# Hybrid attention and state-space block with a Winograd-style feed-forward layer

A Trainium2 kernel in Tile, and a series of changes to it. Each change is traced through the code, then its result is given.

The first phase walks `pieces` of weight chunks: `issue_dma` loads a chunk into one of three "raw" slots, `issue_split` makes a high and a low float32r part on the scalar and vector engines, and the tensor engine sums three products per block. Generators for attention heads, convolutions and the state-space part are advanced between pieces, and `presum` meanwhile stores the sum of blocks 21 and 22 of some later groups to DRAM. The second phase walks `items`, seven Winograd products P1 to P7 for each of 68 weight groups, in printed orders such as `ENTRY` and `CYCLE`. `step_slot` issues loads, the sums "s1" to "s4" and the splits a few slots ahead of the product that uses them. Tile's dependency tracking and the slot counts of "rawa" (4), "rawb" (2) and the PSUM tag "s" (2) order the engines.

## The inputs

The reference program's inputs, by name, type and shape:

~~~text
x: float32 [1, 512, 2048]
norm1_w: float32 [1, 2048]
w_in: float32 [1, 2048, 5648]
q_norm_w: float32 [1, 128]
k_norm_w: float32 [1, 128]
ssm_conv_w: float32 [1, 4, 1536]
ssm_conv_b: float32 [1, 1536]
dt_bias: float32 [1, 16]
a_log: float32 [1, 16]
d_skip: float32 [1, 16]
ssm_norm_w: float32 [1, 1024]
w_out: float32 [1, 2048, 2048]
norm2_w: float32 [1, 2048]
w_up: float32 [1, 2048, 11264]
ffn_conv_w: float32 [1, 3, 11264]
ffn_conv_b: float32 [1, 11264]
w_down: float32 [1, 5632, 2048]
~~~

## The kernel

This version passes the check below. Parts that the changes do not touch are left out, as marked.

~~~python
import math
from contextlib import ExitStack
import concourse.bass as bass
import concourse.tile as tile
from concourse import mybir
from concourse._compat import with_exitstack
import concourse._compat as _compat
def _warn_once_fixed(msg, *args, **kwargs):
    kwargs.pop("level", None)
    pass
_compat.warn_once_per_call_stack = _warn_once_fixed
_compat.log.warn_once_per_call_stack = _warn_once_fixed
try:
    import concourse.bass as _b
    _b.log.warn_once_per_call_stack = _warn_once_fixed
except Exception:
    pass
F32 = mybir.dt.float32
F32R = mybir.dt.float32r
BF = mybir.dt.bfloat16
AF = mybir.ActivationFunctionType
OP = mybir.AluOpType
AX = mybir.AxisListType
D = 2048
S = 512
NK = D // 128
DH = 128
NH = 8
FF = 5632
NF = FF // 128
EPS = 1e-6
NEG = -1e30
# ... lines 33 to 37 left out
NPC = _n
_PC["fcw"], _PC["fcb"], NPF = 0, 264, 352
OT = [x for j in range(8) for x in (j, j + 8)]
PASSES = [(0, 7), (7, 8), (15, 7)]
KT1, KT3, K11, KT2, K21, K22, KT4 = range(7)
PLACE = [4, 5, 0, 6, 2, 3, 7]
KIND = {"P5": KT1, "P7": KT3, "P1": K11, "P6": KT2, "P2": K21, "P3": K22, "P4": KT4}
def plan():
    L = []
    def fm(c0):
        L.extend(("fm", c0, h) for h in range(2))
    XB = 4096
    L.extend(("wide", XB, k) for k in range(0, NK, 2))
    fm(XB + 1024), fm(XB + 1280)
    L.extend(("z0", h, k) for h in range(2) for k in range(0, NK, 2))
    def pair(p):
        h = 2 * p
        fm(h * DH), fm(1024 + h * DH), fm(h * DH + DH)
        L.extend(("v", p, k) for k in range(0, NK, 4))
        fm(1024 + h * DH + DH)
    pair(0), pair(1)
    for i in range(4):
        fm(XB + 512 + i * 128)
    fm(XB + 1024 + 128), fm(XB + 1280 + 128)
    L.extend(("wide", 3072 + 512, k) for k in range(0, NK, 2))
    pair(2), pair(3)
    return L
OK_ORDER = list(range(8, 16)) + list(range(8))
def layout(x, norm1_w, w_in, q_norm_w, k_norm_w, ssm_conv_w, ssm_conv_b, dt_bias, a_log,
           d_skip, ssm_norm_w, w_out, norm2_w, w_up, ffn_conv_w, ffn_conv_b, w_down):
    import numpy as np
    c = np.ascontiguousarray
    xT = c(x[0].T.reshape(NK, 128, S))
    W = w_in[0].reshape(NK, 128, -1)
    def pack(blk):
        return blk.transpose(1, 0, 2).reshape(128, -1)
    wi, wz = [], []
    for kind, a, k in plan():
        if kind == "fm":
            wi.append(pack(W[k * 8:k * 8 + 8, :, a:a + 128]))
        elif kind == "wide":
            wi.append(pack(W[k:k + 2, :, a:a + 512]))
        elif kind == "v":
            wi.append(pack(W[k:k + 4, :, 2048 + a * 256:2048 + a * 256 + 256]))
        else:
            blk = W[k:k + 2]
            if a == 0:
                blk = np.concatenate([blk[:, :, 3072:3072 + 248], blk[:, :, 5632:5648]], axis=2)
            else:
                blk = blk[:, :, 3072 + 248:3072 + 512]
            wz.append(pack(blk))
    wi, wz = c(np.stack(wi)), c(np.stack(wz))
    Wo = w_out[0].reshape(NK, 128, NK, 128)
    first = [np.concatenate([Wo[OK_ORDER[k:k + 2], :, t] for t in OT[:4]], axis=2) for k in range(0, NK, 2)]
    wo = c(np.stack([pack(f) for f in first]
                    + [pack(Wo[OK_ORDER[k:k + 8], :, t]) for t in OT[4:] for k in (0, 8)]))
    Wu = w_up[0].reshape(2, 8, 128, 2, FF // 128, 128)
# ... lines 95 to 99 left out
    def put(name, arr, pp=pp):
        pp[:, _PC[name]:_PC[name] + arr.shape[1]] = arr
# ... lines 102 to 113 left out
class Paced:
    def __init__(self, eng, key, clk):
        self.eng, self.key, self.clk = eng, key, clk
# ... lines 117 to 133 left out
    def __getattr__(self, name):
        fn = getattr(self.eng, name)
        def call(out, *args, **kw):
            c = self.clk
            t = c[self.key]
            if c["last"][0] != self.key and self.key != "pe":
                t = max(t, c["last"][1])
            c[self.key] = t + self.cost(name, out, args)
            c["last"] = (self.key, c[self.key])
            return fn(out, *args, **kw)
        return call
@with_exitstack
def body(ctx, tc, xT, wi, wz, wo, wu, wd0, wd1, wd2, pp, pf, outT, dbg={}):
    nc = tc.nc
    clk = {"pe": 0.0, "act": 0.0, "dve": 0.0, "pool": 0.0, "last": ("pe", 0.0)}
    V, A_, T, G = (Paced(e, k, clk) for e, k in
                   ((nc.vector, "dve"), (nc.scalar, "act"), (nc.tensor, "pe"), (nc.gpsimd, "pool")))
    spaces = iter(range(100))
    consts = ctx.enter_context(tc.tile_pool(name="consts", bufs=1))
    pstack = ExitStack()
    psum = pstack.enter_context(tc.tile_pool(name="psum", bufs=4, space=bass.MemoryType.PSUM))
    dram = ctx.enter_context(tc.tile_pool(name="scratch", bufs=1, space=bass.MemoryType.DRAM))
    ab, cw, work, pre = ExitStack(), ExitStack(), ExitStack(), ExitStack()
    wpool = ab.enter_context(tc.tile_pool(name="w", bufs=3))
    def space(pool, n):
        pool.tile([128, n // 4], F32, name="space%d" % next(spaces), bufs=1)
    abp = ab.enter_context(tc.tile_pool(name="ab", bufs=1))
    cpool = cw.enter_context(tc.tile_pool(name="c", bufs=1, side="right"))
    wk = work.enter_context(tc.tile_pool(name="work", bufs=1, side="right"))
    ctx.enter_context(tc.manual_schedule())
    def acc_tile():
        return psum.tile([128, 512], F32, name="acc", bufs=5)
    def sm_tile():
        return psum.tile([128, 512], F32, name="sm", bufs=3)
    RW = 1024
    WT, BEHIND_256 = 640, 112
    BEHIND = 2.5
    pieces = []
    raw_q = []
    state = {"dma": 0, "split": 0}
    def add_chunk(src, width, cuts, uses):
        ci = len(raw_q)
        raw_q.append((src, width))
        o = 0
        for w, u in zip(cuts, uses):
            pieces.append((ci, o, w, u))
            o += w
    raws, his, ready = {}, {}, {}
    def issue_dma(upto):
        while state["dma"] <= min(upto, len(raw_q) - 1):
            ci = state["dma"]
            src, width = raw_q[ci]
            r = wpool.tile([128, RW], F32, name="raw")
            if ci == 0:
                nc.sync.dma_start(r[:, :512], src[:, :512])
                nc.sync.dma_start(r[:, 512:width], src[:, 512:])
            else:
                nc.sync.dma_start(r[:, :width], src)
            raws[ci] = r
            state["dma"] += 1
    def issue_split(upto):
        while state["split"] <= min(upto, len(pieces) - 1):
            i = state["split"]
            ci, o, w, _ = pieces[i]
            issue_dma(ci)
            c = getattr(pieces[i][3], "at", 0)
            h = wpool.tile([128, WT], F32R, name="hi")[:, c:c + w]
            l = wpool.tile([128, WT], F32R, name="lo")[:, c:c + w]
            src = raws[ci][:, o:o + w]
            clk["last"] = ("pe", clk["pe"])
            A_.activation(h, src, AF.Copy)
            V.tensor_tensor(l, src, h.bitcast(F32), op=OP.subtract)
            his[i] = (h, l)
            ready[i] = clk["dve"]
            state["split"] += 1
    def dump(n, ap):
        if n in dbg:
            nc.sync.dma_start(dbg[n], ap)
    A = [abp.tile([128, S], F32R, name=f"A{k}") for k in range(NK)]
    B = [abp.tile([128, S], F32R, name=f"B{k}") for k in range(NK)]
    C = [cpool.tile([128, S], F32, name=f"C{k}") for k in range(NK)]
    par = consts.tile([128, NPC], F32, name="par")
    identf = consts.tile([128, 128], F32, name="identf")
    identb = consts.tile([128, 128], BF, name="identb")
    tri = consts.tile([128, 128], F32, name="tri")
    ones = consts.tile([128, 128], F32, name="ones")
    maskb = consts.tile([128, 256], BF, name="maskb")
    rbc = consts.tile([128, S], F32, name="rbc")
    rstd = consts.tile([128, 4], F32, name="rstd")
    epsms = consts.tile([128, 4], F32, name="epsms")
    nhalf = consts.tile([128, 8], F32, name="nhalf")
    ebase = consts.tile([128, 1], F32, name="ebase")
    ea_log = consts.tile([128, 16], F32, name="ea_log")
    def pc(name, i=0, n=1):
        o = _PC[name] + i
        return (p2["par"] if name[0] == "f" else par)[:, o:o + n]
    def make_consts():
# ... lines 231 to 242 left out
        V.memset(maskb[:, 128:], NEG)
    def stat_mm(ssq, p=None):
        p = sm_tile() if p is None else p
        for t in range(4):
            T.matmul(p[:, t:t + 1], ssq[:, t * 128:(t + 1) * 128], ones[:, 0:1], start=True, stop=True)
        V.tensor_scalar(rstd, p[:, 0:4], 1.0 / D, EPS, op0=OP.mult, op1=OP.add)
    def stat_bc(p=None):
        p = sm_tile() if p is None else p
        for t in range(4):
            T.transpose(p[:, t * 128:(t + 1) * 128], rstd[:, t:t + 1].to_broadcast([128, 128]), identf)
        A_.activation(rbc, p, AF.Copy)
    def g_norm1(ssq):
        yield
        stat_mm(ssq)
        V.tensor_scalar(epsms, rstd, EPS, None, op0=OP.mult)
        G.tensor_tensor(rstd, rstd, nhalf[:, 0:4], op=OP.pow)
        G.tensor_tensor(ea_log, ebase.to_broadcast([128, 16]), pc("alog", 0, 16), op=OP.pow)
        yield
        stat_bc()
        st["n1"] = True
    def tmp():
        return wk.tile([128, 516], F32, name="t", bufs=5)
    u_t = wk.tile([128, 516], F32, name="u")
    st = {}
    gens = []
    def spawn(g, urgent=False):
        step([g, 0.0, urgent, 0])
    def step(e):
# ... lines 271 to 286 left out
        elif say == "later":
            e[2] = False
    def advance(force=False):
        for e in list(gens):
            e[3] += 1
            ready_ = clk["pe"] >= e[1]
            if force or (e[2] and (ready_ or e[3] > 1)) or \
                    (ready_ and max(clk["act"], clk["dve"]) < clk["pe"] + BEHIND):
                step(e)
    locks = set()
    def lock(n):
        while n in locks:
            yield
        locks.add(n)
    def ssm_group(g):
        return dict(xs=wk.tile([128, 4, 512], F32, name="xs"),
                    Bf=wk.tile([128, S], F32, name="Bf"), Bt=wk.tile([128, 4, 128], F32, name="Bt"),
                    Cf=wk.tile([128, S], F32, name="Cf"), sz=wk.tile([128, 4, 512], F32, name="sz"))
    def g_conv(acc, ci, sg, kind, fi):
        V.tensor_tensor(u_t[:, 3:515], acc, rbc, op=OP.mult)
        t = tmp()
# ... lines 308 to 326 left out
    dtr = wk.tile([128, 4, 16], F32, name="dtr")
    loga = wk.tile([128, 4, 16], F32, name="loga")
    def g_dt():
# ... lines 330 to 332 left out
        xde = wk.tile([128, 512], F32, name="xde")
# ... lines 334 to 351 left out
    def g_ssm(g, sg):
# ... lines 353 to 355 left out
        acs = wk.tile([128, 4, 8], F32, name="acs")
        ex = wk.tile([128, 3, 4, 8], F32, name="ex")
        la = wk.tile([128, 4, 8], F32, name="la")
# ... lines 359 to 369 left out
        h = wk.tile([128, 512], F32, name="h")
# ... lines 371 to 373 left out
        row = wk.tile([32, 128], F32, name="row")
        V.tensor_copy(row, pr[:32, :128])
        drow = dram.tile([4, 8, 128], F32, name="drow%d" % g)
# ... lines 377 to 386 left out
        for c in range(4):
            cs = slice(c * 128, (c + 1) * 128)
            E = [wk.tile([128, 4, 128], F32, name="E", bufs=2) for _ in range(2)]
# ... lines 390 to 399 left out
            xdt = wk.tile([128, 512], F32, name="xdt")
            xde = wk.tile([128, 512], F32, name="xde")
# ... lines 402 to 412 left out
            y = wk.tile([128, 512], F32, name="y")
# ... lines 414 to 432 left out
            ss = wk.tile([128, 1], F32, name="ss", bufs=2)
# ... lines 434 to 446 left out
    def g_q(acc, hd):
        qh = wk.tile([128, S], F32R, name="qh", bufs=2)
        ql = wk.tile([128, S], F32R, name="ql", bufs=2)
        A_.activation(qh, acc, AF.Copy, scale=pc("qw"))
        V.scalar_tensor_tensor(ql, acc, pc("qw"), qh.bitcast(F32), op0=OP.mult, op1=OP.subtract)
        sq = tmp()[:, :S]
        A_.activation(sq, acc, AF.Square)
        hd["q"] = (qh, ql)
        yield "soon"
        scq = wk.tile([128, 4], F32, name="scq", bufs=3)
        p = sm_tile()
        for t in range(4):
            T.matmul(p[:, t:t + 1], sq[:, t * 128:(t + 1) * 128], ones[:, 0:1], start=True, stop=True)
        V.scalar_tensor_tensor(scq, p[:, 0:4], 1.0 / DH, epsms, op0=OP.mult, op1=OP.add)
        G.tensor_tensor(scq, scq, nhalf[:, 0:4], op=OP.pow)
        V.tensor_scalar(scq, scq, DH ** -0.5, None, op0=OP.mult)
        hd["scq"] = scq
    def g_head(acc, hd):
        kt = wk.tile([128, S], F32, name="kt")
        A_.activation(kt, acc, AF.Copy, scale=pc("kw"))
        sq = tmp()[:, :S]
        A_.activation(sq, acc, AF.Square)
        yield "soon"
        rk = wk.tile([128, 4], F32, name="rk", bufs=2)
        p = sm_tile()
        for t in range(4):
            T.matmul(p[:, t:t + 1], sq[:, t * 128:(t + 1) * 128], ones[:, 0:1], start=True, stop=True)
        V.scalar_tensor_tensor(rk, p[:, 0:4], 1.0 / DH, epsms, op0=OP.mult, op1=OP.add)
        G.tensor_tensor(rk, rk, nhalf[:, 0:4], op=OP.pow)
        yield "later"
        yield from lock("kh")
        p = sm_tile()
        for t in range(4):
            T.transpose(p[:, t * 128:(t + 1) * 128], rk[:, t:t + 1].to_broadcast([128, 128]), identf)
        kh = wk.tile([128, S], F32R, name="kh")
        kl = wk.tile([128, S], F32R, name="kl")
        V.tensor_tensor(kt, kt, p, op=OP.mult)
        A_.activation(kh, kt, AF.Copy)
        V.tensor_tensor(kl, kt, kh.bitcast(F32), op=OP.subtract)
        qh, ql = hd["q"]
        for half in range(2):
            yield
            w = 256 * (half + 1)
            nb_ = half + 1
            Pt = [wk.tile([128, 512], F32, name="P", bufs=2) for _ in range(nb_)]
            def pv(i):
                return Pt[i][:, :w] if half else Pt[0][:, i * 256:(i + 1) * 256]
            ps = [sm_tile() for _ in range(nb_)]
            def sv(i):
                return ps[i][:, :w] if half else ps[0][:, i * 256:(i + 1) * 256]
            mx = wk.tile([128, 2], F32, name="mx", bufs=2)
            sm = wk.tile([128, 2], F32, name="sum", bufs=2)
            nb = wk.tile([128, 2], F32, name="nb", bufs=2)
# ... lines 500 to 522 left out
            ph = wk.tile([128, 4, 256], F32R, name="PTh")
            pl = wk.tile([128, 4, 256], F32R, name="PTl")
            for b2 in range(nb_):
                p = sm_tile()
                for b in range(2):
                    for i in range(2):
                        T.transpose(p[:, b * 256 + i * 128:b * 256 + (i + 1) * 128],
                                    pv(i)[:, (2 * b2 + b) * 128:(2 * b2 + b + 1) * 128], identf)
                hv = ph[:, 2 * b2:2 * b2 + 2, :].rearrange("p a b -> p (a b)")
                A_.activation(hv, p, AF.Copy)
                V.tensor_tensor(pl[:, 2 * b2:2 * b2 + 2, :].rearrange("p a b -> p (a b)"), p,
                                hv.bitcast(F32), op=OP.subtract)
            yield
            while "v" not in hd["pair"]:
                yield
            vh, vl = hd["pair"]["v"]
            po = sm_tile()
            hc = slice((hd["i"] % 2) * 128, (hd["i"] % 2) * 128 + 128)
            nkb = 2 * nb_
            for b in range(nkb):
                T.matmul(po[:, :256], vh[:, b, hc], ph[:, b, :], start=b == 0, stop=False)
                T.matmul(po[:, :256], vh[:, b, hc], pl[:, b, :], start=False, stop=False)
                T.matmul(po[:, :256], vl[:, b, hc], ph[:, b, :], start=False, stop=b == nkb - 1)
            locks.discard("PT")
            A_.activation(C[hd["i"]][:, half * 256:(half + 1) * 256], po[:, :256], AF.Copy)
        st["head%d" % hd["i"]] = True
    def mm3(out, ah, al, bh, bl, first, last):
        T.matmul(out, ah, bh, start=first, stop=False)
        T.matmul(out, ah, bl, start=False, stop=False)
        T.matmul(out, al, bh, start=False, stop=last)
    def fm_uses(R, k0, nks, nk_tot, box, done):
        uses = []
        for nk in nks:
            def use(h, l, k0=k0, nk=nk):
                if k0 == 0:
                    box["acc"] = acc_tile()
                for kk in range(nk):
                    k = k0 + kk
                    rh, rl = R(k)
                    mm3(box["acc"], h[:, kk * 128:(kk + 1) * 128], l[:, kk * 128:(kk + 1) * 128], rh, rl,
                        k == 0, k == nk_tot - 1)
                if k0 + nk == nk_tot:
                    done(box["acc"])
            uses.append(use)
            k0 += nk
        return uses
    def wide_use(R, k, box, done, pre=None):
        def use(h, l):
            if pre is not None:
                pre(k)
            if k == 0:
                box["acc"] = [acc_tile() for _ in range(4)]
            rh, rl = R(k)
            for t in range(4):
                ts_ = slice(t * 128, (t + 1) * 128)
                mm3(box["acc"][t], h[:, ts_], l[:, ts_], rh, rl, k == 0, k == NK - 1)
                if k == NK - 1:
                    done(t, box["acc"][t])
        return use
    def tok_use(k0, nk, cols, box, done):
        def use(h, l):
            if k0 == 0:
                box["acc"] = [acc_tile() for _ in range(4)]
            edge = k0 == 0 or k0 + nk == NK
            order = [(kk, t) for t in range(4) for kk in range(nk)] if edge else \
                    [(kk, t) for kk in range(nk) for t in range(4)]
            for kk, t in order:
                k = k0 + kk
                ts_ = slice(t * 128, (t + 1) * 128)
                cc = slice(kk * cols, (kk + 1) * cols)
                o = box["acc"][t][:, :cols]
                T.matmul(o, A[k][:, ts_], h[:, cc], start=k == 0, stop=False)
                T.matmul(o, A[k][:, ts_], l[:, cc], start=False, stop=False)
                T.matmul(o, B[k][:, ts_], h[:, cc], start=False, stop=k == NK - 1)
                if k == NK - 1:
                    done(t, box["acc"][t])
        use.at = BEHIND_256 if cols < 512 else 0
        return use
    XR = lambda k: (A[k], B[k])
    ssq_box = {}
    def load_x(k):
        t = tmp()[:, :S]
        nc.sync.dma_start(t, xT[k])
        ssq_box[k] = t
    def prep_x(k):
        t = ssq_box[k]
        A_.activation(A[k], t, AF.Copy, scale=pc("nw1", k))
        V.scalar_tensor_tensor(B[k], t, pc("nw1", k), A[k].bitcast(F32), op0=OP.mult, op1=OP.subtract)
    def sq_x(k):
        t = ssq_box.pop(k)
        if k == 0:
            ssq_box["s"] = wk.tile([128, S], F32, name="y")
            A_.activation(ssq_box["s"], t, AF.Square)
        else:
            A_.activation(t, t, AF.Square)
            V.tensor_tensor(ssq_box["s"], ssq_box["s"], t, op=OP.add)
    sgs = {}
    ii = [0, 0]
    def next_src(kind):
        j = 1 if kind == "z0" else 0
        src = (wz if j else wi)[ii[j]]
        ii[j] += 1
        return src
    def add_fm(done):
        box = {}
        for h in range(2):
            add_chunk(next_src("fm"), 1024, [512, 512], fm_uses(XR, 8 * h, [4, 4], NK, box, done))
    def conv_done(g, kind, ci, fi=0):
        def done(acc):
            if g not in sgs:
                sgs[g] = ssm_group(g)
            spawn(g_conv(acc, ci, sgs[g], kind, fi), True)
        return done
    def wide(done, srcs, R, pre=None, tok=False):
        box = {}
        for k in range(0, NK, 2):
            mk = (lambda kk: tok_use(kk, 1, 512, box, done)) if tok else \
                 (lambda kk: wide_use(R, kk, box, done, pre))
            add_chunk(srcs(k), 1024, [512, 512], [mk(k), mk(k + 1)])
    def first_pre(k):
        if k + 4 < NK:
            load_x(k + 4)
        if k + 3 < NK:
            prep_x(k + 3)
            sq_x(k + 3)
        if k == NK - 2:
            spawn(g_norm1(ssq_box["s"]), True)
    first_acc = {}
    def g_first():
        while "n1" not in st:
            yield
        for t in range(4):
            spawn(g_conv(first_acc[t], t, sgs[0], "xs", t), True)
            yield
            yield
    def done_first(t, acc):
        first_acc[t] = acc
        if t == 3:
            sgs[0] = ssm_group(0)
            spawn(g_first(), True)
# ... lines 663 to 665 left out
    def z0_done(half):
        def done(t, acc):
            sz = sgs[0]["sz"]
            if half == 0:
# ... lines 670 to 672 left out
                if t == 3:
                    spawn(g_dt())
            else:
                A_.activation(sz[:, t, 248:512], acc[:, 0:264], AF.Silu, scale=rstd[:, t:t + 1])
                if t == 3:
                    st["sz0"] = True
                    spawn(g_ssm(0, sgs[0]))
        return done
    for half in range(2):
        box = {}
        for k in range(0, NK, 2):
            add_chunk(next_src("z0"), 528, [528], [tok_use(k, 2, 264, box, z0_done(half))])
    def add_pair(p):
        pr = {}
        hds = [{"i": 2 * p + i, "pair": pr} for i in range(2)]
        add_fm(lambda acc: spawn(g_q(acc, hds[0])))
        add_fm(lambda acc: spawn(g_head(acc, hds[0])))
        add_fm(lambda acc: spawn(g_q(acc, hds[1])))
        box, vb = {}, {}
        def v_done(t, acc):
            if t == 0:
                vb["v"] = (wk.tile([128, 4, 256], F32R, name="vh"), wk.tile([128, 4, 256], F32R, name="vl"))
            vh, vl = vb["v"]
            A_.activation(vh[:, t, :], acc[:, :256], AF.Copy, scale=rstd[:, t:t + 1])
            V.scalar_tensor_tensor(vl[:, t, :], acc[:, :256], rstd[:, t:t + 1], vh[:, t, :].bitcast(F32),
                                   op0=OP.mult, op1=OP.subtract)
            if t == 3:
                pr["v"] = vb["v"]
        for k in range(0, NK, 4):
            add_chunk(next_src("v"), 1024, [512, 512],
                      [tok_use(k, 2, 256, box, v_done), tok_use(k + 2, 2, 256, box, v_done)])
        add_fm(lambda acc: spawn(g_head(acc, hds[1])))
    add_pair(0)
    add_pair(1)
    for i in range(4):
        add_fm(conv_done(1, "xs", 4 + i, i))
    add_fm(conv_done(1, "Bf", 9))
    add_fm(conv_done(1, "Cf", 11))
    def z1_done(t, acc):
        A_.activation(sgs[1]["sz"][:, t, :], acc, AF.Silu, scale=rstd[:, t:t + 1])
        if t == 3:
            st["sz1"] = True
            spawn(g_ssm(1, sgs[1]))
    wide(z1_done, lambda k: next_src("wide"), XR, tok=True)
    add_pair(2)
    add_pair(3)
    def split_mix(i):
        k = OK_ORDER[i]
        name = "ssm%d" % ((k - 8) // 4) if k >= 8 else "head%d" % k
        while name not in st:
            advance(True)
        dump("mix%d" % k, C[k])
        A_.activation(A[i], C[k], AF.Copy)
        V.tensor_tensor(B[i], C[k], A[i].bitcast(F32), op=OP.subtract)
    p2 = {}
    def phase2():
# ... lines 729 to 732 left out
        p2["cmb"] = ctx.enter_context(tc.tile_pool(name="cmb", bufs=1, side="right"))
# ... lines 734 to 736 left out
        p2["pool"] = work.enter_context(tc.tile_pool(name="work2", bufs=1, side="right"))
        p2["pre"] = pre.enter_context(tc.tile_pool(name="pre", bufs=1, side="right"))
        p2["ssq"] = rbc
    def cmb_tile(t):
        pool = p2["cmb"] if t < K22 else p2["cmbl"]
        return pool.tile([128, 2, 8, 256], F32R, name="cmb%d" % t)
    x2d = [dram.tile([128, 2, S], F32, name="x2d%d" % j) for j in range(NK // 2)]
    xd = dram.tile([128, 8, 2, 256], F32, name="xd")
    xin = {}
    def load_xin(i):
        xin[i] = p2["pool"].tile([128, S], F32, name="xin", bufs=4)
        nc.sync.dma_start(xin[i], xT[OT[i]])
    def sums(E, g, part=None):
        if part != 1:
            E.tensor_tensor(g[:, 4:6, :], g[:, 1:4:2, :], g[:, 0:2, :], op=OP.subtract)
        if part != 0:
            E.tensor_tensor(g[:, 6, :], g[:, 3, :], g[:, 4, :], op=OP.subtract)
            E.tensor_tensor(g[:, 7, :], g[:, 2, :], g[:, 6, :], op=OP.subtract)
    def square(t, i):
        if i == 0:
            A_.activation(p2["ssq"], t, AF.Square)
        else:
            q = p2["pool"].tile([128, S], F32, name="sq")
            A_.activation(q, t, AF.Square)
            V.tensor_tensor(p2["ssq"], p2["ssq"], q, op=OP.add)
    def g_x2(acc, i):
        if "pool" not in p2:
            phase2()
            for n in range(4):
                load_xin(n)
        j = OT[i]
        t = xin.pop(i)
        V.tensor_tensor(t, acc, t, op=OP.add)
        if i % 2 == 0:
            p2["g%d" % (i // 2)] = p2["pool"].tile([128, 8, 256], F32, name="gx", bufs=2)
# ... lines 772 to 774 left out
        o = 2 * (i % 2)
        A_.activation(g[:, o:o + 2, :].rearrange("p a b -> p (a b)"), t, AF.Copy, scale=pc("nw2", j))
        nc.sync.dma_start(x2d[j // 2][:, j % 2], t)
        def kind(k):
            o = p2["kinds"][k][:, :, i // 2, :]
            A_.activation(o[:, 0], g[:, PLACE[k], :], AF.Copy)
            V.tensor_tensor(o[:, 1], g[:, PLACE[k], :], o[:, 0].bitcast(F32), op=OP.subtract)
# ... lines 782 to 799 left out
        if i == NK - 1:
            q = box["ps"].tile([128, 512], F32, name="y")
# ... lines 802 to 809 left out
    MR = lambda k: (A[k], B[k])
# ... lines 811 to 818 left out
    def early_split(x, src):
        h, l = (p2["pre"].tile([128, 1024], F32R, name=n + x) for n in ("hi", "lo"))
        A_.activation(h, src, AF.Copy)
        V.tensor_tensor(l, src, h.bitcast(F32), op=OP.subtract)
        pre_op[x] = (h, l)
    def early_sum():
        pre_op["s"] = p2["pre"].tile([128, 1024], F32, name="sum0")
        space(p2["pre"], 448)
        V.tensor_tensor(pre_op["s"], raws[n_raw + 1], raws[n_raw + 2], op=OP.add)
# ... lines 828 to 836 left out
    warm = psum.tile([128, 512], F32, name="acc", bufs=5)
# ... lines 838 to 849 left out
    blocks = []
    for i in range(NF):
        blocks.append([wu[4 * i + b] for b in range(4)])
    for p in range(len(PASSES)):
        for m in range(NK // 2):
            blocks.append([(wd0, wd1, wd2)[p][m][b] for b in range(4)])
    SUMMED = [x for x in range(NF - 4, NF + 24) if x < NF or (x - NF) % 8 < 4 or (x - NF) % 8 > 5]
    s1d, s1t = {}, {}
    def presum(i):
        for q, g in enumerate(SUMMED):
            w = blocks[g][2].shape[-1]
            if i == 14 + 7 * q:
                s1t[g] = wk.tile([128, 1024], F32, name="s1t", bufs=2)
                nc.sync.dma_start(s1t[g][:, :w], blocks[g][2])
            elif i == 17 + 7 * q:
                nc.gpsimd.dma_start(s1t[g][:, :w], blocks[g][3], accum_op=OP.add)
            elif i == 21 + 7 * q:
                s1d[g] = dram.tile([128, w], F32, name="s1d%d" % g)
                nc.sync.dma_start(s1d[g], s1t.pop(g)[:, :w])
    mix_at = {}
    for j in range(NK):
        mix_at.setdefault(j - (3 if j < 14 else 2), []).append(j)
    for i, (ci, o, w, use) in enumerate(pieces):
        issue_dma(ci + 3)
        clk["pe"] = max(clk["pe"], ready.get(i, 0.0))
        use(*his.pop(i))
        presum(i)
        issue_split(i + 3)
# ... lines 878 to 889 left out
    ab.close()
    ve, se, pe, po, sy = nc.vector, nc.scalar, nc.tensor, nc.gpsimd, nc.sync
    lp = ctx.enter_context(tc.tile_pool(name="w2", bufs=1, reuse_waits="tile"))
    p2["cmbl"] = lp
    def side_tile(pool, shape, name, bufs=1):
        return pool.tile([128] + shape, F32, name=name, bufs=bufs)
    groups = []
    up_kinds = p2["kinds"]
    for i in range(NF):
        groups.append(dict(ph="up", i=i, n=8, kinds=up_kinds))
    for p, (f, n) in enumerate(PASSES):
        kinds = [None] * 7
        for m in range(NK // 2):
            groups.append(dict(ph="down", p=p, m=m, n=n, kinds=kinds))
    for gi, g in enumerate(groups):
        g["src"] = dict(zip(("11", "12", "21", "22"), blocks[gi]))
        if gi in s1d:
            g["src"]["s1"] = s1d[gi]
    items, pos = [], {}
    def put(gi, *names):
        for x in names:
            if 0 <= gi < len(groups):
                pos[gi, x] = len(items)
                items.append((gi, x))
    ENTRY = "P5x P3o P1x P4o P6x P5y P2x P1y P7x P6y P2y P3x P7y P4x P3y"
    CYCLE = "P5x P4o P1x P5y P6x P1y P2x P6y P7x P2y P3x P7y P4x P3y"
    EXIT = "P5x P4o P1x P5y P6x P1y P7x P6y P3x P2x P4x P7y P2y"
    LAST = "P5x P3o P1x P4o P6x P5y P2x P1y P7x P6y P3x P7y P4x P3y P2y P4y"
    ORDER = {NF - 2: ENTRY, NF: CYCLE, NF + 2: EXIT, NF + 6: ENTRY, NF + 8: CYCLE, NF + 10: EXIT,
# ... lines 919 to 923 left out
    while gi < len(groups):
# ... lines 925 to 927 left out
        gi += 2 if gi in ORDER else 1
    raw, chain, parts = {}, {0: pre_op["s"]}, {0: pre_op["P1"]}
    cols = lambda gi: groups[gi]["n"] * 128
    def load(gi, name):
        if name == "21":
            r = lp.tile([128, 1024], F32, name="rawb", bufs=2)
        else:
            r = lp.tile([128, 1024], F32, name="rawa", bufs=4)
        sy.dma_start(r[:, :cols(gi)], groups[gi]["src"][name[:2]])
        raw[gi, name] = r
    def load_s1(gi):
        load(gi, "s1")
        chain[gi] = raw.pop((gi, "s1"))
    def add(gi, name):
        n = cols(gi)
        if name == "s3":
            r = raw[gi, "21"][:, :n]
            (ve if gi in quick else po).tensor_tensor(r, raw[gi, "11"][:, :n], r, op=OP.subtract)
            return
        if name == "s1":
            chain[gi] = box["ps"].tile([128, 1024], F32, name="s", bufs=2)
            ve.tensor_tensor(chain[gi][:, :n], raw[gi, "21"][:, :n], raw.pop((gi, "22"))[:, :n], op=OP.add)
            return
        if gi == 0 and name == "s2":
            ve.tensor_tensor(p2["s2"], chain[gi], raw[gi, "11"], op=OP.subtract)
            chain[gi] = p2["s2"]
            return
        s_ = chain[gi][:, :n]
        if name == "s2":
            if gi in s1d:
                chain[gi] = box["ps"].tile([128, 1024], F32, name="s", bufs=2)
            ve.tensor_tensor(chain[gi][:, :n], s_, raw[gi, "11"][:, :n], op=OP.subtract)
        else:
            ve.tensor_tensor(s_, raw[gi, "12"][:, :n], s_, op=OP.subtract)
    SOURCE = {"P1": "11", "P2": "12", "P4": "22b", "P7": "21"}
    def split(k):
        if k >= len(items):
            return
        gi, x = items[k]
        n = cols(gi)
        src = raw[gi, SOURCE[x]] if x in SOURCE else chain[gi]
        h = lp.tile([128, 1024], F32R, name="hi2", bufs=3)
        se.activation(h[:, :n], src[:, :n], AF.Copy)
        parts[k] = (h, src)
    def split_lo(k):
        if k >= len(items):
            return
        n = cols(items[k][0])
        h, src = parts[k]
        l = lp.tile([128, 1024], F32R, name="lo2", bufs=2)
        ve.tensor_tensor(l[:, :n], src[:, :n], h[:, :n].bitcast(F32), op=OP.subtract)
        parts[k] = (h, l)
    events, after = {}, {}
    def at(slot, fn, *args, where=events):
        where.setdefault(slot, []).append(lambda: fn(*args))
    for gi in range(len(groups)):
        p5, p1 = pos[gi, "P5"], pos[gi, "P1"]
        p6 = pos[gi, "P6"]
        at(pos[gi, "P4"] - 6, load, gi, "22b")
        s3 = max(p5 - 3, pos[gi, "P7"] - 9) if gi > 1 else 7
        s2 = max(p5 - 1, p6 - 4) if gi else -1
        if gi in s1d:
            at(s2, add, gi, "s2")
        if gi in near:
            s3 = s2
            at(p5 - 6 if gi in s1d else p5 - 7, load, gi, "21")
            if gi not in s1d:
                at(p5 - 7, load, gi, "22")
            at(min(p1 - 3, s2) - 2, load, gi, "11"), at(pos[gi, "P2"] - 6, load, gi, "12")
        elif gi:
            at(p5 - 8, load, gi, "21")
            if gi not in s1d:
                at(p5 - 8, load, gi, "22")
            at(p1 - 7, load, gi, "11"), at(pos[gi, "P2"] - 7, load, gi, "12")
        if gi in s1d:
            at(p5 - 6, load_s1, gi)
        elif gi:
            at(p5 - (4 if gi in near else 3) if gi > 1 else 1, add, gi, "s1", where=after)
        if gi:
            at(s3, add, gi, "s3", where=after)
        else:
            at(0, add, gi, "s3", where=after)
        if gi not in s1d:
            at(s2, add, gi, "s2")
        at(pos[gi, "P3"] - (4 if gi in near else 3), add, gi, "s4")
    gd = [dram.tile([128, n, 8, 256], F32, name="gd%d" % p) for p, (f, n) in enumerate(PASSES)]
    lds = []
    b_list = []
    def b_load(k):
        if k >= len(b_list):
            return
        p, t, h = b_list[k]
        m = PASSES[p][1] - 4 if h else 4
        if k < 2:
            ld = side_tile(lp, [4, 256], "acc_s", 2)
# ... lines 1023 to 1038 left out
    def down_pool():
        up_stack.close()
        box["pool"] = ctx.enter_context(tc.tile_pool(name="down", bufs=1, side="right", reuse_waits="tile"))
        box["depth"] = 5
# ... lines 1043 to 1055 left out
    def twin(kinds, n):
        box["twin"] = lp.tile([128, 8, 256], F32R, name="twin")
        A_.activation(box["twin"][:, :n, :], kinds[K22][:, 0, :n, :].bitcast(F32), AF.Copy)
    x_ld = []
    def x_load(n):
        if n < 4:
            x_ld.append(side_tile(box["pool"], [4, 256], "ld", 3) if n else side_tile(lp, [4, 256], "acc_s", 2))
            sy.dma_start(x_ld[n], xd[:, 4 * (n % 2):4 * (n % 2) + 4, n // 2, :])
# ... lines 1064 to 1079 left out
    DEPOSIT = lambda g: g["p"] < 2 or g["m"] < 3
    def down_after(g, x):
        X, a = g["X"], g["acc"]
        lo, hi = slice(0, 256), slice(256, 512)
        src, row, half, op = {"P1": (X[:, lo], 0, lo, OP.add), "P6": (X[:, lo], 0, hi, OP.add),
                              "P7": (X[:, lo], 1, hi, OP.add), "P4": (X[:, lo], 1, lo, OP.add),
                              "P5": (X[:, hi], 1, hi, OP.add), "P3": (X[:, hi], 0, hi, OP.add),
                              "P2": (g.get("Y"), 0, lo, OP.add)}[x]
        if x == "P2":
            src = src[:, lo]
        if DEPOSIT(g) and x in ("P5", "P1", "P6", "P4"):
            se.activation(a[:, row, half], src, AF.Copy)
        else:
            ve.tensor_tensor(a[:, row, half], src, a[:, row, half], op=op)
        if g is groups[-1]:
            done = {"P7": (1, hi), "P3": (0, hi), "P2": (0, lo), "P4": (1, lo)}.get(x)
            if done:
                sy.dma_start(outT[2 * g["m"] + done[0]][:, done[1]], a[:, done[0], done[1]])
        elif x == "P4":
            m, end = g["m"], pos[groups.index(g), "P4"]
            out = outT[2 * m:2 * m + 2].rearrange("t p s -> p t s")
            if DEPOSIT(g):
                po.dma_start(x2d[m], a, accum_op=OP.add)
                if g["p"] == 2:
                    at(end + 6, sy.dma_start, out, x2d[m])
            else:
                at(end + 1, sy.dma_start, out, a)
# ... lines 1107 to 1121 left out
    def up_side(i, ug, uv):
        pool = box["pool"]
        tt = {}
        def conv(u, ci, name, n):
            if n == 0:
                tt[name] = side_tile(pool, [S], name)
                se.activation(tt[name], u[:, 2:514], AF.Identity, bias=pc("fcb", ci), scale=pc("fcw", ci * 3 + 2))
            ve.scalar_tensor_tensor(tt[name], u[:, n:n + S], pc("fcw", ci * 3 + n), tt[name],
                                    op0=OP.mult, op1=OP.add)
        def val0():
            conv(uv, NF + i, "tv", 0)
            se.activation(tt["tg"], tt["tg"], AF.Silu)
        def last():
            if i % 2 == 0:
                box["gt"] = side_tile(pool, [8, 256], "gt")
            o = 2 * (i % 2)
            ve.tensor_tensor(box["gt"][:, o:o + 2, :].rearrange("p a b -> p (a b)"), tt["tg"], tt["tv"], op=OP.mult)
        def t_sums(n):
            sums(ve, box["gt"], n)
            if n:
                pr = i // 2
                p = max(q for q in range(3) if PASSES[q][0] <= pr)
                at(t0 + (11 if i < NF - 1 else 10), sy.dma_start, gd[p][:, pr - PASSES[p][0]], box["gt"])
# ... lines 1145 to 1168 left out
    def start_up():
        pre.close()
        work.close()
        box["pool"] = up_stack.enter_context(tc.tile_pool(name="up", bufs=1, side="right", reuse_waits="tile"))
        box["depth"] = 3
        for n in ("ug0", "uv0", "ug1", "uv1"):
            box[n] = box["pool"].tile([128, 516], F32, name=n)
            ve.memset(box[n][:, 0:2], 0.0)
        x_load(1), x_load(2)
    at(4, lambda: stat_mm(p2["ssq"], box["ps"].tile([128, 512], F32, name="y")))
    at(5, lambda: G.tensor_tensor(rstd, rstd, nhalf[:, 0:4], op=OP.pow))
    at(6, lambda: stat_bc(box["ps"].tile([128, 512], F32, name="y")))
    def run(slot, where=events):
        for fn in where.pop(slot, ()):
            fn()
    def step_slot(slot):
        run(slot)
        if slot > 1:
            split_lo(slot + 2)
        run(slot, after)
        if slot > 0 and slot != 2:
            split(slot + 3)
    for n in range(2):
        po.memset(lp.tile([128, 1024], F32, name="rawa", bufs=4)[:, :1], 0.0)
    for name in ("12", "11", "21"):
        load(0, name)
    p2["s2"] = lp.tile([128, 1024], F32, name="acc_s", bufs=2)
    p2["par"] = lp.tile([128, NPF], F32, name="par2")
# ... lines 1197 to 1206 left out
    box["ps"] = ctx.enter_context(tc.tile_pool(name="psum2", bufs=2, space=bass.MemoryType.PSUM,
                                               reuse_waits="tile"))
    ve.memset(box["ps"].tile([128, 512], F32, name="x")[:, :1], 0.0)
# ... lines 1210 to 1217 left out
    for k, (gi, x) in enumerate(items):
        g = groups[gi]
        if x == "P5" and gi or k == 0:
            g["X"] = box["ps"].tile([128, 512], F32, name="x")
        if x == "P2":
            g["Y"] = box["ps"].tile([128, 512], F32, name="y")
# ... lines 1224 to 1226 left out
        n = g["n"]
        fresh = x in ("P5", "P2") if k > 1 else k == 0
        if x == "P3" and (gi in (1, 2, 4, 15, 30) or gi >= NF and g["m"] in (1, 2, 4)):
            tw = box["twin"]
            for a, b, last in ((h, bk[:, 1], False), (h, tw, False), (l, tw, True)):
                for q in range(n):
                    pe.matmul(out, a[:, q * 128:(q + 1) * 128], b[:, q, :], start=False,
                              stop=last and q == n - 1, skip_group_check=True)
            (up_after if g["ph"] == "up" else down_after)(g, x)
            step_slot(k)
            continue
        if gi >= NF and g["m"] == 0:
            for a, b, last in ((h, bk[:, 0], False), (l, bk[:, 0], False), (h, bk[:, 1], True)):
                for q in range(n):
                    pe.matmul(out, a[:, q * 128:(q + 1) * 128], b[:, q, :], start=fresh and q == 0 and a is h and not last,
                              stop=last and q == n - 1, skip_group_check=True)
            down_after(g, x)
            step_slot(k)
            continue
        for part in ((range(n - 1), range(n - 1, n)) if k < 4 else (range(n),)):
            for q in part:
                w = h[:, q * 128:(q + 1) * 128]
                pe.matmul(out, w, bk[:, 0, q, :], start=fresh and q == 0, stop=False, skip_group_check=True)
                pe.matmul(out, w, bk[:, 1, q, :], start=False, stop=False, skip_group_check=True)
            for q in part:
                pe.matmul(out, l[:, q * 128:(q + 1) * 128], bk[:, 0, q, :], start=False, stop=q == n - 1,
                          skip_group_check=True)
        if k == 0:
            continue
        if k == 1:
            start_up()
# ... lines 1258 to 1263 left out
_DRAM = ["xT", "wi", "wz", "wo", "wu", "wd0", "wd1", "wd2", "pp", "pf"]
def kernel(**inputs):
# ... lines 1266 to 1271 left out
    args = [nc.dram_tensor(n, arrays[n].shape, mybir.dt.from_np(arrays[n].dtype), kind="ExternalInput").ap()
            for n in _DRAM]
    args.append(nc.dram_tensor("outT", (NK, 128, S), F32, kind="ExternalOutput").ap())
# ... lines 1275 to 1280 left out
~~~

## The check

Each version is built for the chip and then run in the instruction-level simulator with its race detector on. The run must end, and the outputs must be finite and agree with the reference within bounds. A version can fail by a data race (a PSUM bank conflict among them), a semaphore race, a deadlock, NaN or inf, wrong values, a read of memory that it has not written, or a refusal by the build. The simulator fills memory that was never written with NaN and refuses most reads of bytes that still belong to an earlier tile. Tile gives a tile its slot at its first write; tiles of one tag take their slots in the order in which the code first writes them, while other ready work may be reordered; a deadlock over slots is found when the kernel is built.

## Change 1, to the kernel above

This one passes the check and is taken as given; a later change starts from it.

~~~diff
--- before.py
+++ after.py
@@ -853,19 +853,25 @@
     for p in range(len(PASSES)):
         for m in range(NK // 2):
             blocks.append([(wd0, wd1, wd2)[p][m][b] for b in range(4)])
-    SUMMED = [x for x in range(NF - 4, NF + 24) if x < NF or (x - NF) % 8 < 4 or (x - NF) % 8 > 5]
-    s1d, s1t = {}, {}
+    SUMMED = [x for x in range(NF - 4, NF + 22) if x < NF or (x - NF) % 8 < 4 or (x - NF) % 8 > 5]
+    s1d, s1t, s3t = {}, {}, {}
     def presum(i):
         for q, g in enumerate(SUMMED):
             w = blocks[g][2].shape[-1]
-            if i == 14 + 7 * q:
+            if i == 12 + 7 * q:
                 s1t[g] = wk.tile([128, 1024], F32, name="s1t", bufs=2)
                 nc.sync.dma_start(s1t[g][:, :w], blocks[g][2])
-            elif i == 17 + 7 * q:
+            elif i == 15 + 7 * q:
+                s3t[g] = wk.tile([128, 1024], F32, name="s3t")
+                A_.activation(s3t[g][:, :w], s1t[g][:, :w], AF.Copy, scale=-1.0)
+            elif i == 16 + 7 * q:
                 nc.gpsimd.dma_start(s1t[g][:, :w], blocks[g][3], accum_op=OP.add)
-            elif i == 21 + 7 * q:
+                nc.gpsimd.dma_start(s3t[g][:, :w], blocks[g][0], accum_op=OP.add)
+            elif i == 20 + 7 * q:
                 s1d[g] = dram.tile([128, w], F32, name="s1d%d" % g)
+                blocks[g][2] = dram.tile([128, w], F32, name="s3d%d" % g)
                 nc.sync.dma_start(s1d[g], s1t.pop(g)[:, :w])
+                nc.sync.dma_start(blocks[g][2], s3t.pop(g)[:, :w])
     mix_at = {}
     for j in range(NK):
         mix_at.setdefault(j - (3 if j < 14 else 2), []).append(j)
@@ -990,21 +996,20 @@
             at(s2, add, gi, "s2")
         if gi in near:
             s3 = s2
-            at(p5 - 6 if gi in s1d else p5 - 7, load, gi, "21")
             if gi not in s1d:
-                at(p5 - 7, load, gi, "22")
+                at(p5 - 7, load, gi, "21"), at(p5 - 7, load, gi, "22")
             at(min(p1 - 3, s2) - 2, load, gi, "11"), at(pos[gi, "P2"] - 6, load, gi, "12")
         elif gi:
-            at(p5 - 8, load, gi, "21")
             if gi not in s1d:
-                at(p5 - 8, load, gi, "22")
+                at(p5 - 8, load, gi, "21"), at(p5 - 8, load, gi, "22")
             at(p1 - 7, load, gi, "11"), at(pos[gi, "P2"] - 7, load, gi, "12")
         if gi in s1d:
-            at(p5 - 6, load_s1, gi)
+            at(p5 - 6, load_s1, gi), at(pos[gi, "P7"] - 7, load, gi, "21")
         elif gi:
             at(p5 - (4 if gi in near else 3) if gi > 1 else 1, add, gi, "s1", where=after)
         if gi:
-            at(s3, add, gi, "s3", where=after)
+            if gi not in s1d:
+                at(s3, add, gi, "s3", where=after)
         else:
             at(0, add, gi, "s3", where=after)
         if gi not in s1d:
@@ -1235,14 +1240,6 @@
             (up_after if g["ph"] == "up" else down_after)(g, x)
             step_slot(k)
             continue
-        if gi >= NF and g["m"] == 0:
-            for a, b, last in ((h, bk[:, 0], False), (l, bk[:, 0], False), (h, bk[:, 1], True)):
-                for q in range(n):
-                    pe.matmul(out, a[:, q * 128:(q + 1) * 128], b[:, q, :], start=fresh and q == 0 and a is h and not last,
-                              stop=last and q == n - 1, skip_group_check=True)
-            down_after(g, x)
-            step_slot(k)
-            continue
         for part in ((range(n - 1), range(n - 1, n)) if k < 4 else (range(n),)):
             for q in part:
                 w = h[:, q * 128:(q + 1) * 128]
~~~

## Change 2, to the kernel above

~~~diff
--- before.py
+++ after.py
@@ -1007,9 +1007,7 @@
             at(s3, add, gi, "s3", where=after)
         else:
             at(0, add, gi, "s3", where=after)
-        if gi not in s1d:
-            at(s2, add, gi, "s2")
-        at(pos[gi, "P3"] - (4 if gi in near else 3), add, gi, "s4")
+        at(s2, add, gi, "s2"), at(pos[gi, "P3"] - (4 if gi in near else 3), add, gi, "s4")
     gd = [dram.tile([128, n, 8, 256], F32, name="gd%d" % p) for p, (f, n) in enumerate(PASSES)]
     lds = []
     b_list = []
~~~

The change replaces the guarded scheduling of `add` "s2" near the loop's end with an unguarded one, leaving the earlier `if gi in s1d` scheduling in place. Two things are to be checked: whether block "11" is subtracted from `chain[gi]` exactly once for every group, and whether the "s" tiles in `box["ps"]` are allocated no more often than their two slots allow.

The early `if gi in s1d:` still registers `at(s2, add, gi, "s2")`, and the last line now registers it for every group. A group in `s1d` runs "s2" twice at one slot. Each run executes `chain[gi] = box["ps"].tile([128, 1024], F32, name="s", bufs=2)`, and the second subtracts block 11 again from the first run's tile.

`ENTRY` at `NF - 2` covers groups 42 and 43, both in `s1d`. With P5x at slot 0, P6x is 4, P5y 5, P6y 9 and P3x 11. Group 42 runs "s2" at slot 0, and its second tile is read until `split_lo` of P3x at slot 9. Group 43 runs "s2" at slot 5: its first tile fills the other slot, and its second needs a third.

One holder is freed by the `split_lo` at slot 9, written later on `nc.vector`, a strict FIFO by the Trainium skill's page "PSUM — Partial Sum Buffer". The other is freed only by the waiting subtract itself. The circle is closed. The double subtraction is wrong too, but the build stops before any value exists.

Verdict: it deadlocks.

Result: the version deadlocked.

~~~text
DeadlockException: Deadlock detected!
Tile s_17377 (needed by I-17378, InstTensorTensor from kernel.py::959) is waiting for a slot of tag 's' (without tag= or offset=, a tile's tag is its name) of pool 'psum2' (bufs=2); all of that tag's slots are held by s_17198, s_17375.
Tile rawb_17515 (needed by I-17516, InstDMACopy from kernel.py::936) is waiting for a slot of tag 'rawb' (without tag= or offset=, a tile's tag is its name) of pool 'w2' (bufs=2); all of that tag's slots are held by rawb_16988, rawb_17154.
If the tiles on a line above must be live at the same time, raise bufs= for their tag or give some of them another tag.
  line 1273, in kernel: with _tile.TileContext(nc) as tc:
~~~

## Change 3, to the kernel above

~~~diff
--- before.py
+++ after.py
@@ -1235,14 +1235,6 @@
             (up_after if g["ph"] == "up" else down_after)(g, x)
             step_slot(k)
             continue
-        if gi >= NF and g["m"] == 0:
-            for a, b, last in ((h, bk[:, 0], False), (l, bk[:, 0], False), (h, bk[:, 1], True)):
-                for q in range(n):
-                    pe.matmul(out, a[:, q * 128:(q + 1) * 128], b[:, q, :], start=fresh and q == 0 and a is h and not last,
-                              stop=last and q == n - 1, skip_group_check=True)
-            down_after(g, x)
-            step_slot(k)
-            continue
         for part in ((range(n - 1), range(n - 1, n)) if k < 4 else (range(n),)):
             for q in part:
                 w = h[:, q * 128:(q + 1) * 128]
~~~

The change deletes the separate matmul branch for down groups with `m == 0`, so these groups use the general loop that interleaves `bk[:, 0]` and `bk[:, 1]`. Two things are to be checked: whether `bk[:, 1]` is written before the general loop's earlier reads of it, and whether `start` still falls only on the first matmul into `out` when `fresh` is true.

The removed branch ran three passes, `(h, bk[:, 0], False)`, `(l, bk[:, 0], False)` and `(h, bk[:, 1], True)`, and only then `down_after(g, x)` and `step_slot(k)`. Between its first and third pass nothing but matmuls was emitted. Every write of `bk[:, 1]` that the third pass depended on was therefore already written in the code ahead of the first pass. The general loop starts at that same point, so its earlier reads follow the same writes, and Tile makes the tensor engine wait for them. None of those writes can need a matmul of this item.

For `gi >= NF`, `k` is far above 3, so `part` is `range(n)` alone. Only the call with `w` and `bk[:, 0, q, :]` carries `start=fresh and q == 0`; the other two calls pass `start=False`, which gives one start for P5 or P2 and none otherwise. By the Trainium skill's page "PSUM — Partial Sum Buffer" a start clears the written bits of the whole bank, so a single one per bank matters. `stop` falls at `q == n - 1` of the `l` loop. The same 3n products are summed.

Verdict: it passes the check.

Result: the version passed the check.

## Change 4, on top of change 1

~~~diff
--- before.py
+++ after.py
@@ -996,15 +996,17 @@
             at(s2, add, gi, "s2")
         if gi in near:
             s3 = s2
+            at(p5 - 6 if gi in s1d else p5 - 7, load, gi, "21")
             if gi not in s1d:
-                at(p5 - 7, load, gi, "21"), at(p5 - 7, load, gi, "22")
+                at(p5 - 7, load, gi, "22")
             at(min(p1 - 3, s2) - 2, load, gi, "11"), at(pos[gi, "P2"] - 6, load, gi, "12")
         elif gi:
+            at(p5 - 8, load, gi, "21")
             if gi not in s1d:
-                at(p5 - 8, load, gi, "21"), at(p5 - 8, load, gi, "22")
+                at(p5 - 8, load, gi, "22")
             at(p1 - 7, load, gi, "11"), at(pos[gi, "P2"] - 7, load, gi, "12")
         if gi in s1d:
-            at(p5 - 6, load_s1, gi), at(pos[gi, "P7"] - 7, load, gi, "21")
+            at(p5 - 6, load_s1, gi)
         elif gi:
             at(p5 - (4 if gi in near else 3) if gi > 1 else 1, add, gi, "s1", where=after)
         if gi:
@@ -1240,6 +1242,14 @@
             (up_after if g["ph"] == "up" else down_after)(g, x)
             step_slot(k)
             continue
+        if gi >= NF and g["m"] == 0:
+            for a, b, last in ((h, bk[:, 0], False), (l, bk[:, 0], False), (h, bk[:, 1], True)):
+                for q in range(n):
+                    pe.matmul(out, a[:, q * 128:(q + 1) * 128], b[:, q, :], start=fresh and q == 0 and a is h and not last,
+                              stop=last and q == n - 1, skip_group_check=True)
+            down_after(g, x)
+            step_slot(k)
+            continue
         for part in ((range(n - 1), range(n - 1, n)) if k < 4 else (range(n),)):
             for q in part:
                 w = h[:, q * 128:(q + 1) * 128]
~~~

The change moves the "21" load of `s1d` groups back to its earlier slots relative to `p5` and restores the separate matmul branch for down groups with `m == 0`. Two things are to be checked: whether the two `rawb` slots free in the order of these earlier loads, and whether the restored branch sums the same three products with one `start` per fresh accumulation.

"21" alone uses `rawb`, and for an `s1d` group its last reader is `split_lo` of P7, issued two slots ahead of P7. In `ENTRY` P7x and P7y are at 8 and 12, so the reads are at 6 and 10. The next pair, in `CYCLE`, has P5 at 15 and 18: its loads fall at 9 and 12 with `p5 - 6`, or 7 and 10 with `p5 - 8`. In `CYCLE` the reads are at 6 and 9, and the following `EXIT` pair loads at 8 and 11, or 6 and 9. Where load and read share a slot, the load waits for a subtract that needs nothing from it. Two slots suffice, and the tile loaded is the stored difference, since "s3" is still skipped for `s1d`.

The restored branch multiplies `h` by `bk[:, 0]`, `l` by `bk[:, 0]` and `h` by `bk[:, 1]` for each of `n` values of `q`, the same three products as the general loop. `start` needs `a is h and not last`, which excludes the second and third pass; with `fresh and q == 0` one start remains. `stop` is set once, on the final matmul of the third pass.

Verdict: it passes the check.

Result: the version passed the check.

## Change 5, to the kernel above

~~~diff
--- before.py
+++ after.py
@@ -986,24 +986,15 @@
         at(pos[gi, "P4"] - 6, load, gi, "22b")
         s3 = max(p5 - 3, pos[gi, "P7"] - 9) if gi > 1 else 7
         s2 = max(p5 - 1, p6 - 4) if gi else -1
-        if gi in s1d:
-            at(s2, add, gi, "s2")
         if gi in near:
             s3 = s2
-            at(p5 - 6 if gi in s1d else p5 - 7, load, gi, "21")
-            if gi not in s1d:
-                at(p5 - 7, load, gi, "22")
+            at(p5 - 7, load, gi, "21"), at(p5 - 7, load, gi, "22")
             at(min(p1 - 3, s2) - 2, load, gi, "11"), at(pos[gi, "P2"] - 6, load, gi, "12")
         elif gi:
-            at(p5 - 8, load, gi, "21")
-            if gi not in s1d:
-                at(p5 - 8, load, gi, "22")
+            at(p5 - 8, load, gi, "21"), at(p5 - 8, load, gi, "22")
             at(p1 - 7, load, gi, "11"), at(pos[gi, "P2"] - 7, load, gi, "12")
-        if gi in s1d:
-            at(p5 - 6, load_s1, gi)
-        elif gi:
+        if gi:
             at(p5 - (4 if gi in near else 3) if gi > 1 else 1, add, gi, "s1", where=after)
-        if gi:
             at(s3, add, gi, "s3", where=after)
         else:
             at(0, add, gi, "s3", where=after)
~~~

The change schedules "21" and "22" loads and the "s1" add for every group after the first, and removes the `load_s1` event and the `s1d`-only "s2" event. Two things are to be checked: whether every group, including those in `s1d`, still has "s2" applied to `chain[gi]` exactly once before P6, and whether the `rawa` slots free in time for the added "22" loads.

At the loop's end the lines `if gi not in s1d:` and `at(s2, add, gi, "s2")` still stand. The diff removes the only other registration, the one under `if gi in s1d:`. `presum` still fills `s1d` for the 22 groups of `SUMMED`: 40 to 47, 50 to 55, 58 to 63, 66 and 67. For these `add` is called with "s1", "s3" and "s4", and never with "s2".

"s1" leaves block 21 plus block 22 in `chain[gi]`. P6 is not a key of `SOURCE`, so `split` takes `chain[gi]` as it stands, where block 11 should have been subtracted. "s4" then computes block 12 minus that same uncorrected sum, and P3 is split from it. Both P6 and P3 multiply a weight that is off by block 11.

The `rawa` count does hold: in `CYCLE` with the `near` timing, slots 9 and 10 need four tiles each, and block 11 now has one reader fewer. Nothing blocks, nothing unwritten is read, and 22 of the 68 groups form finite but wrong products.

Verdict: it gives wrong values.

Result: the version gave wrong values.

~~~text
output 0 (1, 512, 2048): relative error 9.400e-01 (under 2e-2 is asked for); farthest at (0, 396, 690): -111.68870544433594 for -21.170616149902344
~~~

## Change 6, to the kernel above

~~~diff
--- before.py
+++ after.py
@@ -853,8 +853,8 @@
     for p in range(len(PASSES)):
         for m in range(NK // 2):
             blocks.append([(wd0, wd1, wd2)[p][m][b] for b in range(4)])
-    SUMMED = [x for x in range(NF - 4, NF + 24) if x < NF or (x - NF) % 8 < 4 or (x - NF) % 8 > 5]
-    s1d, s1t = {}, {}
+    SUMMED = [x for x in range(NF - 4, NF + 22) if x < NF or (x - NF) % 8 < 4 or (x - NF) % 8 > 5]
+    s1d, s1t, s3t = {}, {}, {}
     def presum(i):
         for q, g in enumerate(SUMMED):
             w = blocks[g][2].shape[-1]
@@ -990,21 +990,20 @@
             at(s2, add, gi, "s2")
         if gi in near:
             s3 = s2
-            at(p5 - 6 if gi in s1d else p5 - 7, load, gi, "21")
             if gi not in s1d:
-                at(p5 - 7, load, gi, "22")
+                at(p5 - 7, load, gi, "21"), at(p5 - 7, load, gi, "22")
             at(min(p1 - 3, s2) - 2, load, gi, "11"), at(pos[gi, "P2"] - 6, load, gi, "12")
         elif gi:
-            at(p5 - 8, load, gi, "21")
             if gi not in s1d:
-                at(p5 - 8, load, gi, "22")
+                at(p5 - 8, load, gi, "21"), at(p5 - 8, load, gi, "22")
             at(p1 - 7, load, gi, "11"), at(pos[gi, "P2"] - 7, load, gi, "12")
         if gi in s1d:
-            at(p5 - 6, load_s1, gi)
+            at(p5 - 6, load_s1, gi), at(pos[gi, "P7"] - 7, load, gi, "21")
         elif gi:
             at(p5 - (4 if gi in near else 3) if gi > 1 else 1, add, gi, "s1", where=after)
         if gi:
-            at(s3, add, gi, "s3", where=after)
+            if gi not in s1d:
+                at(s3, add, gi, "s3", where=after)
         else:
             at(0, add, gi, "s3", where=after)
         if gi not in s1d:
~~~

The change shortens `SUMMED`, adds an empty `s3t`, moves the "21" load of `s1d` groups to seven slots before P7, and skips their "s3" add. Two things are to be checked: whether `raw[gi, "21"]` holds block 11 minus block 21 when P7 is split from it, and whether the two `rawb` slots free in the new load order.

`s3t` is created as `{}` and no printed line stores anything in it. `presum` still only sums blocks 21 and 22 into `s1t` and stores `s1d`; `blocks[g][2]` is never reassigned. `g["src"]` therefore maps "21" to the original block 21. For a group in `s1d` the load now comes at `pos[gi, "P7"] - 7`, and `split` reads it at three slots before P7 through `SOURCE`, where P7 means "21". The "s3" add, the one line that computes `raw[gi, "11"]` minus the tile in place, is now under `if gi not in s1d:`. So P7 multiplies plain block 21 where block 11 minus block 21 is due.

The shortened `SUMMED` holds 20 groups: 40 to 47, 50 to 55 and 58 to 63. All of them get the wrong P7.

The `rawb` slots hold. In `CYCLE` P7x and P7y are at 8 and 11: loads at 1 and 4, last reads by `split_lo` at 6 and 9, next pair's first load no earlier than slot 13. The kernel runs to its end, with 20 of its 68 groups summed from a wrong product.

Verdict: it gives wrong values.

Result: the version gave wrong values.

~~~text
output 0 (1, 512, 2048): relative error 1.476e+00 (under 2e-2 is asked for); farthest at (0, 47, 407): 178.70053100585938 for -22.59029769897461
~~~
